# A change to a kernel

A Trainium2 kernel in raw Bass. Each change is traced through the code before it is run; then its result is given, and at the end why.

## The inputs

From the reference program:

~~~python
D_MODEL = 1024
BATCH = 1
SEQ = 512
DEPTH = 2
F32 = jnp.float32
N_MIXERS = 4
N_META = 16
EXPAND = 2
D_INNER = EXPAND * D_MODEL
RMS_EPS = 1e-6
LN_EPS = 1e-5
ROPE_THETA = 10000.0
Q_BLOCK = 128
HY_SHORT = 3
HY_EMB = 33
HY_BANDS = (HY_EMB - 1) // 2
HY_HIDDEN = 64
HY_SHORT_DECAY_PCT = 0.3
HY_LONG_DECAY_PCT = 1.5
HY_DECAY_TARGET = 1e-2
HY_FILTER_EPS = 1e-6
DA_HEAD_DIM = 64
DA_V_DIM = 2 * DA_HEAD_DIM
DA_HEADS = D_INNER // DA_V_DIM
DA_QK = DA_HEADS * 2 * DA_HEAD_DIM
DA_NORM_EPS = 1e-5
GDN_HEAD_DIM = 128
GDN_V_HEADS = D_INNER // GDN_HEAD_DIM
GDN_K_HEADS = GDN_V_HEADS // 2
GDN_QK = GDN_K_HEADS * GDN_HEAD_DIM
GDN_SHORT = 3
GDN_CHUNK = 64
CF_WIDTH = 31
N_A = (DEPTH + 3) // N_MIXERS
N_B = (DEPTH + 2) // N_MIXERS
N_C = (DEPTH + 1) // N_MIXERS
N_D = DEPTH // N_MIXERS
DEPTH_2 = 1
HEAD_DIM = 64
NEG_INF = -1e30
Q_BLOCK_2 = 64
A_HEADS = 8
IDX_HEADS = 8
IDX_DIM = 32
DSA_TOPK_MAX = 256
B_HEADS = 8
B_KV_HEADS = 2
B_GROUP = B_HEADS // B_KV_HEADS
CMP_LEN = 32
def setup_inputs(seed=0):
    out = dict(first_inputs(seed))
    for name, value in second_inputs(seed + 1).items():
        if name != "x":
            out[name + "_2"] = value
    return out
def setup_inputs(seed=0):
    import zlib
    import numpy as np
    out = dict(_drawn_inputs(seed))
    spreads = {}
    factors = {'hy_f_b1': 8.0,
     'hy_f_b2': 6.544,
     'hy_f_b3': 5.294,
     'hy_f_freq': 6.596,
     'da_subln': 3.635,
     'norm_mix_2': 4.785,
     'pe_k_2': 8.0,
     'w1_k_2': 2.672,
     'w2_k_2': 2.895,
     'pe_v_2': 3.696,
     'norm_ffn_2': 2.826,
     'b_group_2': 5.207,
     'b_expert_2': 6.355,
     'norm_final_2': 2.825}
    for name, (base, spread) in spreads.items():
        noise = np.random.default_rng([zlib.crc32(name.encode()), seed]).standard_normal(out[name].shape)
        drawn = base * np.exp(spread * noise) if base else spread * noise
        out[name] = jnp.asarray(drawn.astype(out[name].dtype))
    for name, factor in factors.items():
        out[name] = (out[name] * factor).astype(out[name].dtype)
    return out
~~~

## The kernel

This version passes the check below. Parts that the changes do not touch are left out, as marked.

~~~python
import math
import numpy as np
import concourse.bass as bass
from concourse import mybir
from contextlib import ExitStack
F32 = mybir.dt.float32
F32R = mybir.dt.float32r
I32 = mybir.dt.int32
U32 = mybir.dt.uint32
ALU = mybir.AluOpType
ACT = mybir.ActivationFunctionType
AX = mybir.AxisListType
T = 528
L = 512
NM = 16
D = 1024
# ... lines 17 to 21 left out
EMPTY = 0x4000
NB, NX = 39, 7
# ... lines 24 to 29 left out
        self.handles, self.counts, self.table = {}, {}, {}
    def mark(self, name, *event):
        return self.step(name, event, 1)
    def land(self, name, *event):
        return self.step(name, event, 16)
    def step(self, name, event, by):
        self.counts[name] = self.counts.get(name, 0) + by
        self.table[name, event] = self.counts[name]
# ... lines 38 to 45 left out
    def wait_ge(self, name, *event):
        self.until(name, self.signals.reached(name, event))
    def own(self, name):
        self.until(name, self.signals.counts.get(name, 0))
# ... lines 50 to 54 left out
    def then_inc(self, handle, by):
        return self
# ... lines 57 to 66 left out
def hi_part(e, hi, src, scale=1.0):
    return e.activation(hi, src, ACT.Copy, bias=0.0, scale=scale)
def lo_part(e, lo, src, hi):
    return e.tensor_tensor(lo, src, hi.bitcast(F32), ALU.subtract)
# ... lines 71 to 74 left out
def act(e, out, in_, func, bias=0.0, scale=1.0, accum=None):
    return e.activation(out, in_, func, bias=bias, scale=scale, accum_out=accum)
def ts(e, out, a, s1, s2, op0, op1=None):
    if op1 is None:
        return e.tensor_scalar(out, a, s1, None, op0)
    return e.tensor_scalar(out, a, s1, s2, op0, op1)
def halves(x):
    return x.rearrange("p (a b) -> p a b", a=2)
def wide(x, n):
    return x.unsqueeze(2).broadcast_to([128, x.shape[1], n])
def rows(x, n=4):
    return x.unsqueeze(1).broadcast_to([128, n, x.shape[1]])
# ... lines 87 to 89 left out
def build(nc, stack, I, C, out):
    S = Signals()
    mark, land = S.mark, S.land
    def sb(name, shape, dt, at):
        return nc.alloc_sbuf_tensor_at(name, shape, dt, offset=at, align_bytes=16)
# ... lines 95 to 152 left out
    SLOTS = sorted(range(NB), key=lambda x: (x + 0.5) / 32 if x < 32 else (x - 32 + 0.75) / NX)
# ... lines 154 to 172 left out
    EX, ER, ES = first["gu", 0, 0], 6, 4
# ... lines 174 to 214 left out
    def sync_weights(e, w, last):
        for i in each_chunk("sync", last):
            if gathered(i):
                continue
            raw_free(w, i)
            k, c, pieces = chunks[i]
            dst = raw_of(i).rearrange("p (k c) -> p k c", k=k)
            for where, src in pieces:
                e.dma_start(where(dst), src).then_inc(*land(landing(i), i))
    def gather_weights(e, w, last):
        for i in each_chunk("gather", last):
# ... lines 226 to 229 left out
            dst = raw_of(i).rearrange("p (k c) -> p k c", k=k)
            e.indirect_dma_start(where(dst), None, src, bass.IndirectOffsetOnAxis(index, 0), bounds_check=src.shape[0] - 1,
                                 oob_is_err=False).then_inc(*land(landing(i), i))
    def scalar_weights(e, w, last):
        for i in each_chunk("scalar", last):
            w.wait_ge(landing(i), i)
            if i >= EX + ES:
                w.wait_ge("w.done", i - ES)
            elif i == EX + 3:
                w.wait_ge("ro.pe", "logits")
            elif i == EX + 2:
                w.wait_ge("hnd")
            elif i >= NS and i not in ASIDE:
                w.wait_ge("w.done", next(x for x in range(i - NS, -1, -NS) if x not in ASIDE))
            if i == first["vgw"]:
                all_split(w)
            elif i == first["qi"]:
                w.wait_ge("w.done", DAO + 2)
            elif i == first["ki"]:
                w.wait_ge("dao.act", "sin", 3)
            elif i == first["ka"]:
                w.wait_ge("w.done", DAO + 7)
            if i == DAO:
                rotations_over(w)
            elif i == DAO + 1:
                w.wait_ge("da.vec", "p", 14, 2)
            elif i == DAO + 2:
                w.wait_ge("da.pe", "pv", 15)
            hi_part(e, split_of(i)[0], raw_of(i)).then_inc(*mark("w.hi", i))
    def lo_weights(e, w, engine, last):
        for i in each_chunk(engine, last):
            if lo_by(i)[0] == f"w.lo.{engine}":
                w.wait_ge("w.hi", i)
                if i == DAO:
                    w.wait_ge("da.vec", "p", 14, 3)
                elif i == DAO + 1:
                    w.wait_ge("da.vec", "v", 15)
                hi, lo = split_of(i)
                lo_part(e, lo, raw_of(i), hi).then_inc(*mark(*lo_by(i)))
    at = RING + 8192 * 7
    HN = at
    hn_h, hn_l = (sb(n, [128, 8, T], F32R, HN + 16896 * i) for i, n in enumerate(("hn_h", "hn_l")))
    at += 2 * 16896
    HT = at
    hT = sb("hT", [128, 8, T], F32, at)
    at += 16896
    ident = sb("ident", [128, 128], F32, at)
    ones = sb("ones", [128, 128], F32, at + 512)
    identr = sb("identr", [128, 128], F32R, at + 1024)
    VECN = 400
    vec = sb("vec", [128, VECN], F32, at + 1536)
    at = (at + 1536 + 4 * VECN + 24 + 31) // 32 * 32
    SQ = at
    sq = [sb(f"sq{i}", [128, T], F32, at + 2112 * i) for i in range(2)]
    at += 4224
    FREE = at
    ps = stack.enter_context(nc.psum_tensor("ps", [128, 8, 512], F32))
    bank = [ps[:, i, :] for i in range(8)]
    pairs = [ps[:, 2 * i:2 * i + 2, :] for i in range(4)]
    eps6, eps5 = vec[:, 396:397], vec[:, 397:398]
    hb, mb = vec[:, 332:348], vec[:, 348:396]
# ... lines 291 to 296 left out
    col, V, VPLACE = 0, {}, []
    for name, ap, n in VROWS:
        if col % 128 + n > 128:
            col = (col // 128 + 1) * 128
        V[name] = vec[:, col:col + n]
        VPLACE.append((ap, col // 128, col % 128, n))
        col += n
    VUSED = [max(r + n for _, b, r, n in VPLACE if b == x) for x in range(3)]
# ... lines 305 to 339 stand in the diff
                t = e.transpose(o, xin[j][:, 128 * k:128 * k + 128], ident[:])
            t.then_inc(*mark("in.pe", "x", k))
# ... lines 342 to 408 stand in the diff
                                   ALU.mult).then_inc(*mark(f"{x}.vec", "scaled", k))
            if k % 2 == 0:
                w.wait_ge(f"{x}.vec", "scaled", k)
                e.tensor_tensor(hT[:, k, T - n:T], hT[:, k, T - n:T], y[:, k, :], ALU.add).then_inc(*mark(f"{x}.vec", "h", k))
    def gpsimd_post(e, w, x, y, n):
        for k in range(1, 8, 2):
            w.wait_ge(f"{x}.vec", "scaled", k)
            e.tensor_tensor(hT[:, k, T - n:T], hT[:, k, T - n:T], y[:, k, :], ALU.add).then_inc(*mark(f"{x}.pool", "h", k))
    def added(w, x, k):
        w.wait_ge(f"{x}.pool" if k % 2 else f"{x}.vec", "h", k)
    PH = FREE
# ... lines 420 to 444 stand in the diff
    c1 = [sb(f"c1{i}", [128, T], F32, PH2 + 14848 + 2112 * i) for i in range(3)]
    x1 = [sb(f"x1{i}", [128, T], F32, PH2 + 21184 + 2112 * i) for i in range(2)]
    th = [sb(f"th{i}", [128, T], F32, PH2 + 25408 + 2112 * i) for i in range(2)]
# ... lines 448 to 481 left out
    def pair_free(w, step):
        if step >= 4:
            kind, x, _ = HY[step - 4]
            if kind == "net":
                w.wait_ge("hy.vec", "net", x)
# ... lines 487 to 493 stand in the diff
            if kind == "net":
# ... lines 495 to 498 left out
                for i in range(2):
                    t = e.matmul(pr[0:64, i, 0:265], lhsT=fw[x][:], rhs=src[:, 265 * i:265 * i + 265], start=True, stop=True)
# ... lines 501 to 503 left out
            n = first["hy", j, s]
# ... lines 505 to 514 stand in the diff
            else:
# ... lines 516 to 522 left out
    def scalar_hyena(e, w):
# ... lines 524 to 529 stand in the diff
                if x == 2:
                    first_norm_over(w)
                    w.wait_ge("hy.act", "net", 2)
                    for hi, src in hdn_pieces(slice(0, 64)):
                        hi_part(e, hi, src).then_inc(*mark("hy.act", "hdn"))
# ... lines 535 to 546 left out
            if s < 3:
# ... lines 548 to 553 left out
                act(e, halves(cc[:]), src, ACT.Identity, bias=mb[:, q:q + 1],
                    scale=V["conv_w1"][:, q:q + 1]).then_inc(*mark("hy.act", "evicted", x))
# ... lines 556 to 564 left out
            e.scalar_tensor_tensor(x, y, -c, x, ALU.mult, ALU.add).then_inc(*mark("vec"))
# ... lines 566 to 622 left out
    def sync_hyena(e, w):
        last = first["hyo", 0] - 1
# ... lines 625 to 632 stand in the diff
                    e.dma_start(fv[:, i:i + 1], I["hy_f_" + name].rearrange("a p -> p a")).then_inc(*land("f"))
            if j == 5:
                w.wait_ge("hy.act", "net", 2)
                e.dma_start(mraw0[:].rearrange("p a b c -> p a (b c)"), C["mats"][:, 0:2]).then_inc(*land("m"))
                e.dma_start(mraw2[:].rearrange("p a b c -> p a (b c)"), C["mats"][:, 2:6]).then_inc(*land("m"))
                e.dma_start(tl_raw[:], C["tl"]).then_inc(*land("m"))
                first_norm_over(w)
                sync_w4(e, w, 0)
            for s in (1, 2, 0, 3):
# ... lines 642 to 648 stand in the diff
        w.wait_ge("hy.act", "evicted", (7, 3, 1))
# ... lines 650 to 886 left out
        hi, lo, src = (flh[i], fll[i], fsum[:, i]) if i < 2 else (flx[0:9], flx[0:9], fsum[0:9, i])
# ... lines 888 to 1210 left out
    BLOCKS = ((0, 16), (16, 144), (144, 272), (272, 400), (400, T))
    BLOCKS_OF = ((0, 1, 2), (3, 4))
    A = FREE
# ... lines 1214 to 1309 left out
            e.tensor_tensor(sqa[:, c], sqa[:, c], sq[m % 2][:, c], ALU.add).then_inc(*mark("hyo.vec", "acc", m, i))
# ... lines 1311 to 1350 left out
        e.tensor_tensor(oT[:, k, c], oT[:, k, c], r1[:, c] if z else bank[7][:, 0:272], ALU.mult).then_inc(*mark("n1.vec", "scaled", z, k))
# ... lines 1352 to 1363 left out
    at = A + 32768
# ... lines 1365 to 1458 left out
        width = L if s in (0, 3) else T
        half = width // 2
# ... lines 1461 to 1479 left out
        width, half, a = unit_at(s, i)
# ... lines 1481 to 1626 left out
        width, half, a = unit_at(s, i)
# ... lines 1628 to 1964 left out
        act(e, sq[m % 2][:, c] if m else sqa2[:], dao_out(m, i), ACT.Square).then_inc(*mark("dao.act", "sq", *tile(m, i)))
# ... lines 1966 to 1982 left out
        w.wait_ge("dao.act", "sq", *tile(m, i))
# ... lines 1984 to 1986 left out
            e.tensor_tensor(sqa2[:, c], sqa2[:, c], sq[m % 2][:, c], ALU.add).then_inc(*mark("dao.vec", "acc", *tile(m, i)))
# ... lines 1988 to 1998 left out
                e.tensor_copy(pf[:], pi[:]).then_inc(*mark("vec"))
# ... lines 2000 to 2041 left out
    at = A + 24576
# ... lines 2043 to 2051 left out
    at = A + 29184
# ... lines 2053 to 2063 left out
    at = B
# ... lines 2065 to 2081 left out
    at = B
# ... lines 2083 to 2105 left out
    ROT = {0: (qi_h[:, 0, :], qi_l[:, 0, :], 2, 1.0, None), 1: (qi_h[:, 1, :], qi_l[:, 1, :], 2, 1.0, None),
# ... lines 2107 to 2176 left out
        hi, lo, tab, scale, _ = ROT[rot]
# ... lines 2178 to 2256 left out
        elif x in values_at:
# ... lines 2258 to 2268 left out
        hi, lo = ROT[rot][0:2]
# ... lines 2270 to 2383 left out
        e.tensor_tensor(oT2[:, k, c], oT2[:, k, c], bank[7 - z][:, 0:256], ALU.mult).then_inc(*mark("p1.vec", "scaled", z, k))
# ... lines 2385 to 2475 left out
                    e.scalar_tensor_tensor(tabs_r[:, t, :], tabs[:, t, :], 1.0, rr2[:], ALU.mult, ALU.mult).then_inc(*mark("n2.vec", "table", t))
# ... lines 2477 to 2514 left out
        hi, lo = PT["a" if z == "a" else "b"][2 * (n // 2 % 2) + r]
# ... lines 2516 to 2707 left out
        hi, lo = cT(i)
# ... lines 2709 to 2726 left out
        dst = oaT if z == "a" else obT
# ... lines 2728 to 2796 left out
    at = B + 32768
# ... lines 2798 to 2800 left out
    at = A + 38400
# ... lines 2802 to 3139 left out
    def vector_out2(e, w):
# ... lines 3141 to 3163 left out
        for m in range(8):
            n = first["wo", m // 2]
            lo_weights(e, w, "vec", n + 1)
# ... lines 3167 to 3169 left out
                w.wait_ge("o2.pe", "wo", m)
# ... lines 3171 to 3176 stand in the diff
        for g in range(4):
            lo_weights(e, w, "pool", first["wo", g] + 1)
# ... lines 3179 to 3181 left out
    at = A
    acc = sb("acc", [128, 4, D], F32, at)
# ... lines 3184 to 3187 left out
    ys = [sb(f"ys{i}", [128, D], F32, at + 45056 + 4096 * i) for i in range(2)]
# ... lines 3189 to 3193 left out
    gn = sb("gn", [128, D], F32, at + 4096)
# ... lines 3195 to 3198 left out
    at += 16384
# ... lines 3200 to 3206 stand in the diff
    e32 = sb("e32", [128, 2, 4, 32], F32, at + 2880)
# ... lines 3208 to 3223 stand in the diff
    assert at <= TOP - 96 - 8192 - 4096, at
# ... lines 3225 to 3231 stand in the diff
        e.dma_start(wr[:, :, 4:36], I["w_expert_2"][0].rearrange("(k p) c -> p k c", p=128)).then_inc(*land("ro"))
        e.dma_start(rbias[:, 0:4], I["b_group_2"][0].partition_broadcast(128)).then_inc(*land("ro"))
        e.dma_start(rbias[:, 4:36], I["b_expert_2"][0].partition_broadcast(128)).then_inc(*land("ro"))
        e.dma_start(gf[:], I["norm_final_2"].partition_broadcast(128)).then_inc(*land("ro"))
# ... lines 3236 to 3252 stand in the diff
        return e.matmul(bank[6][0:36, :], lhsT=wr[:, k, :], rhs=hT[:, k, T - L:T], start=(k == 0), stop=(k == 7))
    def tensor_tokens(e, b, j, k):
        return e.transpose(b[:, 128 * (k % 4):128 * (k % 4) + 128], hT[:, k, 16 + 128 * j:144 + 128 * j], ident[:])
    def tensor_router_beside(e, w, m):
        if m < 4:
            return
        j = m - 4
# ... lines 3260 to 3265 stand in the diff
        for k in ((0, 1), (2, 3), (4,), (5,))[j]:
            tensor_logits(e, w, k)
    def tensor_router(e, w):
# ... lines 3269 to 3276 left out
            tensor_tokens(e, bank[j], j, 7).then_inc(*mark("ro.pe", "acc", j, 1))
# ... lines 3278 to 3282 left out
        w.wait_ge("ro.act", "acc", 3, 0)
        w.wait_ge("ro.vec", "sums")
        w.wait_ge("ro.pool", "below")
        w.wait_ge("ro.pool", "zero")
# ... lines 3287 to 3296 stand in the diff
            w.wait_ge("ro.pe", "acc", j, 1)
            act(e, hnt[:, j, 0:512], bank[j], ACT.Square, accum=rs[:, 9, j:j + 1]).then_inc(*mark("ro.act", "sq", j, 1))
        w.wait_ge("ro.vec", "ss")
        act(e, rs[:, 10], rs[:, 9], ACT.Sqrt, bias=eps6, scale=1.0 / D).then_inc(*mark("ro.act", "sqrt"))
# ... lines 3301 to 3309 stand in the diff
        e.tensor_reduce(top, x, AX.X, ALU.max).then_inc(*mark("ro.vec"))
        w.own("ro.vec")
        e.tensor_tensor(d, x, wide(top, n), ALU.subtract).then_inc(*mark("ro.vec"))
        w.own("ro.vec")
        e.scalar_tensor_tensor(eq, d, 0.0, rows(names), ALU.is_ge, ALU.mult).then_inc(*mark("ro.vec"))
# ... lines 3315 to 3317 left out
        if hot is not None:
            e.tensor_tensor(hot, rows(names), wide(idx, n), ALU.is_equal).then_inc(*mark("ro.vec"))
            w.own("ro.vec")
    def vector_router_weights(e, w):
        w.wait_ge("ro")
        for k in range(8):
# ... lines 3324 to 3331 stand in the diff
        e.reciprocal(rs[:, 10], rs[:, 10]).then_inc(*mark("ro.vec", "r"))
        w.own("ro.vec")
        w.wait_ge("ro.pe", "lg")
        e.tensor_tensor(lg[:], bank[7][:, 0:144].rearrange("p (j c) -> p j c", j=4), wide(rs[:, 10], 36), ALU.mult).then_inc(*mark("ro.vec", "lg"))
        w.own("ro.vec")
        e.tensor_tensor(lg[:], lg[:], rows(rbias[:]), ALU.add).then_inc(*mark("ro.vec", "lg"))
        lx = lg[:, :, 4:36]
        vector_first(e, w, lg[:, :, 0:4], 4, iot[:, 0:4], rs[:, 0], e4[:, 0], e4[:, 1], rs[:, 1], None, "group")
        w.wait_ge("ro.act", "exp4")
        e.tensor_reduce(rs[:, 2], e4[:, 0], AX.X, ALU.add).then_inc(*mark("ro.vec"))
        w.own("ro.vec")
        e.reciprocal(rs[:, 2], rs[:, 2]).then_inc(*mark("ro.vec"))
        e.tensor_tensor(e32[:, 0], rows(iot[:, 4:36]), wide(rs[:, 1], 32), ALU.not_equal).then_inc(*mark("ro.vec"))
# ... lines 3345 to 3358 left out
        e.reciprocal(rs[:, 8], rs[:, 8]).then_inc(*mark("ro.vec"))
        w.own("ro.vec")
        e.tensor_tensor(wv[:, 0:4], rs[:, 8], rs[:, 2], ALU.mult).then_inc(*mark("ro.vec"))
# ... lines 3362 to 3369 stand in the diff
        count, x = b[:, 128:160], scan[0][:, 16:48]
        ts(e, x, count, 128.5, None, ALU.is_gt).then_inc(*mark("ro.vec"))
# ... lines 3372 to 3378 left out
        earlier, up_to = scan[1][:, 15:47], scan[1][:, 16:48]
        rk, bef, q1, q3, ex, bl = [ra[:, i] for i in range(6)]
# ... lines 3381 to 3399 left out
        e.tensor_tensor(bl, bl, ex, ALU.subtract).then_inc(*mark("ro.vec"))
        w.own("ro.vec")
        e.tensor_tensor(bl, bl, q1, ALU.mult).then_inc(*mark("ro.vec"))
        w.own("ro.vec")
# ... lines 3404 to 3419 stand in the diff
        e.tensor_reduce(xe[:], f7, AX.X, ALU.add).then_inc(*mark("ro.vec"))
        w.own("ro.vec")
        e.scalar_tensor_tensor(xb[:, :, 0:2], wide(xe[:], 2), 256.0, rows(iot[:, 75:77], NX), ALU.mult, ALU.add).then_inc(*mark("ro.vec"))
        e.scalar_tensor_tensor(xb[:, :, 2:3], wide(xe[:], 1), 128.0, rows(iot[:, 77:78], NX), ALU.mult, ALU.add).then_inc(*mark("ro.vec"))
        w.own("ro.vec")
        e.tensor_copy(slot_rows[:], xb[:, :, 0:3]).then_inc(*mark("ro.vec", "slot_rows"))
        lo_weights(e, w, "vec", EX + ES - 1)
    def gpsimd_router(e, w):
        w.wait_ge("o2.vec", "merged", 7)
        e.memset(ohs[:, 4], 0.0).then_inc(*mark("ro.pool", "zero"))
# ... lines 3430 to 3447 stand in the diff
        if n >= 4:
            w.wait_ge("mo.pe", "x", n - 4, 1)
        else:
            w.wait_ge("ro.pool", "xg")
        e.indirect_dma_start(xg[n % 4][:], None, hnd, bass.IndirectOffsetOnAxis(tok[:, SLOTS[n]:SLOTS[n] + 1], 0), bounds_check=L - 1,
                             oob_is_err=False).then_inc(*land(f"mo.x{n % 4}", n))
    def gpsimd_scatter(e, w, n):
        w.wait_ge("mo.act", "y", n, 0)
        w.wait_ge("mo.act", "y", n, 1)
        e.indirect_dma_start(yd, bass.IndirectOffsetOnAxis(dst[:, SLOTS[n]:SLOTS[n] + 1], 0), ys[n % 2][:], None, bounds_check=2 * L - 1,
                             oob_is_err=False).then_inc(*land(f"mo.y{n % 2}", n))
# ... lines 3459 to 3539 left out
    def scalar_down(e, w, n):
        scalar_weights(e, w, first["dn", n] + 2)
        for g in range(2):
            if g:
                w.wait_ge("w.done", first["dn", n])
            else:
# ... lines 3546 to 3553 stand in the diff
                sync_weights(e, w, first["gu", n, 1] + ER)
            if n:
# ... lines 3556 to 3562 stand in the diff
                tensor_gate_up(e, w, n)
            if n + 1 < NB:
                tensor_turn_x(e, w, n + 1)
            if n:
                tensor_down(e, w, n - 1)
# ... lines 3568 to 3573 stand in the diff
                scalar_gate_up(e, w, n)
            if n + 1 < NB:
# ... lines 3576 to 3628 left out
            e.tensor_tensor(f[:, 0, :], f[:, 0, :], f[:, 1, :], ALU.add).then_inc(*mark("fin.vec", "pair", j))
# ... lines 3630 to 3684 left out
    def gpsimd(e, w):
# ... lines 3686 to 3697 left out
        gpsimd_router(e, w)
# ... lines 3699 to 3705 stand in the diff
        tensor_da(e, w)
# ... lines 3707 to 3716 left out
        upcoming.update(sync=0, gather=0, scalar=0, vec=0, pool=0, choose=0)
    begin()
    for engine in (sync, scalar, vector, gpsimd, tensor):
        engine(Dry(), Waits(Dry(), S))
    for name in S.counts:
        S.handles[name] = stack.enter_context(nc.semaphore("s_" + name.replace(".", "_")))
# ... lines 3723 to 3729 left out
def constants():
# ... lines 3731 to 3739 left out
    lo, hi = math.log(1e-2) / 1.5, math.log(1e-2) / 0.3
    deltas = np.abs(np.linspace(lo, hi, E, dtype=np.float32))
    decay = np.exp(-t * deltas[None, :]).astype(np.float32)
    both = np.zeros((2, 265, E), np.float32)
    both[0] = decay[0:265]
# ... lines 3745 to 3792 left out
    c["fr"] = np.stack([np.tile(inv64, 4), np.tile(np.concatenate([-one32, one32]), 2), np.tile(inv32, 8),
                        np.tile(np.concatenate([-one16, one16]), 4)], axis=1).astype(np.float32)
    q = np.arange(512)
    n = np.arange(32)
    ok = (16 * n[None, :] + 31 <= q[:, None]) & (n[None, :] < 31)
    c["cmask"] = np.ascontiguousarray(ok.reshape(4, 128, 32).transpose(1, 0, 2)).astype(np.float32)
    e = np.arange(32)
# ... lines 3800 to 3806 stand in the diff
         "da_lambda", "da_subln", "da_w_out", "positions_2", "norm_mix_2", "w_in_2", "pe_k_2", "w1_k_2", "w2_k_2",
         "pe_v_2", "w1_v_2", "w2_v_2", "w_br_a_2", "w_br_b_2", "w_out_2", "norm_ffn_2", "w_group_2", "b_group_2",
         "w_expert_2", "b_expert_2", "w_gate_up_2", "w_down_2", "norm_final_2"]
def kernel(**inputs):
# ... lines 3811 to 3813 left out
    arrays, I, C = {}, {}, {}
    for name in _USED:
        a = np.ascontiguousarray(inputs[name])
        arrays["in_" + name] = a
        I[name] = nc.dram_tensor("in_" + name, a.shape, mybir.dt.from_np(a.dtype), kind="ExternalInput").ap()
    for name, a in constants().items():
        a = np.ascontiguousarray(a)
        arrays["c_" + name] = a
        C[name] = nc.dram_tensor("c_" + name, a.shape, mybir.dt.from_np(a.dtype), kind="ExternalInput").ap()
# ... lines 3823 to 3826 left out
~~~

## The check

Each version is built for the chip and then run in the instruction-level simulator with its race detector on. The run must end, and the outputs must be finite and agree with the reference within bounds. A version can fail by a data race, a semaphore race, a deadlock, NaN or inf, wrong values, a read of memory that it has not written, or a refusal by the build. The simulator fills memory that was never written with NaN and refuses most reads of bytes that still belong to an earlier tile.

## Change 1, to the kernel above

~~~diff
--- before.py
+++ after.py
@@ -305,35 +305,54 @@
     hkeep = nc.dram_tensor("hkeep", (128, 8 * T), F32).ap()
     xin = [sb(f"xin{i}", [128, D], F32, FREE + 4096 * i) for i in range(5)]
     vst = [sb(f"vst{i}", [128, 128], F32, FREE + 20480 + 512 * i) for i in range(3)]
+    xsq = [sb(f"xsq{i}", [128, D], F32, FREE + 22016 + 4096 * i) for i in range(5)]
+    rc = sb("rc", [128, 5], F32, FREE + 67584)
     def sync_inputs(e, w):
+        e.dma_start(xin[4][0:16, :], I["meta"]).then_inc(*land("x0"))
         for j in range(4):
-            e.dma_start(xin[j][:], I["x"][0, 128 * j:128 * j + 128, :]).then_inc(*land("x"))
-        e.dma_start(xin[4][0:16, :], I["meta"]).then_inc(*land("x"))
+            e.dma_start(xin[j][:], I["x"][0, 128 * j:128 * j + 128, :]).then_inc(*land(f"x{j + 1}"))
+        sync_weights(e, w, 0)
         for ap, b, r, n in VPLACE:
             e.dma_start(vst[b][r:r + n, :], ap.rearrange("(k p) -> k p", p=128)).then_inc(*land("v"))
         sync_weights(e, w, 2)
     def gpsimd_inputs(e, w):
         e.memset(ident[:], 0.0).then_inc(*mark("in.pool", "zero"))
+        e.memset(eps6, 1e-6).then_inc(*mark("in.pool", "eps"))
+        e.memset(rc[:, 0:1], 1.0).then_inc(*mark("in.pool", "rc"))
         e.memset(ones[:], 1.0).then_inc(*mark("in.pool", "ones"))
         w.wait_ge("in.pool", "zero")
         e.affine_select(out=ident[:], in_=ident[:], compare_op=ALU.not_equal, fill=1.0, base=0, pattern=[[-1, 128]],
                         channel_multiplier=1).then_inc(*mark("in.pool", "ident"))
-        e.memset(eps6, 1e-6).then_inc(*mark("in.pool", "eps"))
         e.memset(eps5, 1e-5).then_inc(*mark("in.pool", "eps"))
-    def tensor_inputs(e, w):
-        w.wait_ge("in.pool", "ident")
+    def vectors_at(b):
+        return pairs[3][:, b % 2, (264, 264, 392)[b]:(264, 264, 392)[b] + VUSED[b]]
+    def tensor_vectors(e, w):
         w.wait_ge("v")
         for b in range(3):
             n = VUSED[b]
-            e.transpose(bank[b][:, 0:n], vst[b][0:n, :], ident[0:n, 0:n]).then_inc(*mark("in.pe", "vec", b))
-        w.wait_ge("x")
+            t = e.transpose(vectors_at(b), vst[b][0:n, :], ident[0:n, 0:n])
+        t.then_inc(*mark("in.pe", "vec"))
+    def tensor_factors(e, w):
+        w.wait_ge("n0.vec", "r")
+        for j, (a, b) in enumerate(BLOCKS):
+            for i in range(2):
+                c, d = max(a, 264 * i), min(b, 264 * i + 264)
+                if c < d:
+                    t = e.matmul(pairs[3][:, i, c - 264 * i:d - 264 * i], lhsT=rc[:, j:j + 1].broadcast_to([128, 128]),
+                                 rhs=ident[:, c - a:d - a], start=True, stop=True)
+        t.then_inc(*mark("n0.pe", "r"))
+    def tensor_inputs(e, w):
+        w.wait_ge("in.pool", "ident")
+        for j in range(5):
+            w.wait_ge(f"x{j}")
         for k in range(8):
-            pr = pairs[k % 4]
-            if k < 2:
-                w.wait_ge("in.vec", "vec", k + 1)
-            if k >= 4:
-                w.wait_ge("in.act", "x", k - 4)
-                w.wait_ge("in.vec", "x", k - 4)
+            pr = pairs[k % 3]
+            if k == 4:
+                tensor_factors(e, w)
+            elif k == 5:
+                tensor_vectors(e, w)
+            if k >= 3:
+                w.wait_ge("in.vec", "x", k - 3)
             e.transpose(pr[:, 0, 0:16], xin[4][0:16, 128 * k:128 * k + 128], ident[0:16, 0:16])
             for j in range(4):
                 o = pr[:, 0, 16 + 128 * j:144 + 128 * j] if j < 3 else pr[:, 1, 0:128]
@@ -342,67 +361,38 @@
     def scalar_inputs(e, w):
         w.wait_ge("in.pool", "ident")
         hi_part(e, identr[:], ident[:]).then_inc(*mark("in.act", "identr"))
-        for k in range(8):
-            w.wait_ge("in.pe", "x", k)
-            act(e, hT[:, k, 0:400], pairs[k % 4][:, 0, 0:400], ACT.Copy).then_inc(*mark("in.act", "x", k))
-    def vector_inputs(e, w):
+        w.wait_ge("in.pool", "rc")
+        act(e, rc[:, 4:5], eps6, ACT.Sqrt).then_inc(*mark("in.act", "table"))
+        w.wait_ge("in.act", "table")
+        for j in range(5):
+            n = 128 if j else 16
+            w.wait_ge(f"x{j}")
+            act(e, xsq[j][0:n, :], xin[j - 1 if j else 4][0:n, :], ACT.Square, accum=rc[0:n, j:j + 1]).then_inc(*mark("n0.act", "sq"))
+        w.own("n0.act")
+        act(e, rc[:], rc[:], ACT.Sqrt, bias=eps6, scale=1.0 / D).then_inc(*mark("n0.act", "sqrt"))
+    def vector_vectors(e, w):
+        w.wait_ge("in.pe", "vec")
         for b in range(3):
             n = VUSED[b]
-            w.wait_ge("in.pe", "vec", b)
-            e.tensor_copy(vec[:, 128 * b:128 * b + n], bank[b][:, 0:n]).then_inc(*mark("in.vec", "vec", b))
-        w.own("in.vec")
+            e.tensor_copy(vec[:, 128 * b:128 * b + n], vectors_at(b)).then_inc(*mark("in.vec", "vec"))
+    def vector_biases(e, w):
         ts(e, hb, V["b_in"][:, 48:64], 0.5, None, ALU.mult).then_inc(*mark("in.vec", "hb"))
         e.tensor_tensor(mb, V["conv_w1"], V["b_in"][:, 0:48], ALU.mult).then_inc(*mark("in.vec", "mb0"))
         w.wait_ge("in.vec", "mb0")
         e.tensor_tensor(mb, mb, V["conv_b"], ALU.add).then_inc(*mark("in.vec", "mb"))
-        for k in range(8):
-            w.wait_ge("in.pe", "x", k)
-            e.tensor_copy(hT[:, k, 400:528], pairs[k % 4][:, 1, 0:128]).then_inc(*mark("in.vec", "x", k))
-    def scalar_rstd(e, w, x, src, n, width, eps, r, banks, ready):
-        for k in range(width):
-            ready(w, k)
-            if k >= 2:
-                w.wait_ge(f"{x}.pe", "sq", k - 2)
-            act(e, sq[k % 2][:, 0:n], src(k), ACT.Square).then_inc(*mark(f"{x}.act", "sq", k))
-        w.wait_ge("in.pool", "eps")
-        w.wait_ge(f"{x}.pe", "sq", width - 1)
-        half = n // 2 if n > 512 else n
-        for i in range(n // half):
-            act(e, r[:, half * i:half * i + half], banks[i][:, 0:half], ACT.Sqrt, bias=eps,
-                scale=1.0 / (128 * width)).then_inc(*mark(f"{x}.act", "sqrt"))
-    def tensor_rstd(e, w, x, n, width, banks):
-        half = n // 2 if n > 512 else n
-        w.wait_ge("in.pool", "ones")
-        for k in range(width):
-            w.wait_ge(f"{x}.act", "sq", k)
-            for i in range(n // half):
-                t = e.matmul(banks[i][:, 0:half], lhsT=ones[:], rhs=sq[k % 2][:, half * i:half * i + half],
-                             start=(k == 0), stop=(k == width - 1))
-            t.then_inc(*mark(f"{x}.pe", "sq", k))
-    def vector_rstd(e, w, x, r):
-        w.wait_ge(f"{x}.act", "sqrt")
-        e.reciprocal(r, r).then_inc(*mark(f"{x}.vec", "r"))
-        w.wait_ge(f"{x}.vec", "r")
-    def scalar_norm(e, w, x, n, tmp):
-        for k in range(8):
-            w.wait_ge(f"{x}.vec", "scaled", k)
-            hi_part(e, hn_h[:, k, 0:n], tmp[k % 2][:, 0:n]).then_inc(*mark(f"{x}.act", "hi", k))
-    def vector_norm(e, w, x, src, g, n, tmp, r):
-        for k in range(8):
-            if k >= 2:
-                w.wait_ge(f"{x}.act", "hi", k - 2)
-                normed(w, x, k - 2)
-            e.scalar_tensor_tensor(tmp[k % 2][:, 0:n], src(k), g[:, k:k + 1], r[:, 0:n], ALU.mult,
-                                   ALU.mult).then_inc(*mark(f"{x}.vec", "scaled", k))
-            if k % 2:
-                w.wait_ge(f"{x}.act", "hi", k)
-                lo_part(e, hn_l[:, k, 0:n], tmp[1][:, 0:n], hn_h[:, k, 0:n]).then_inc(*mark(f"{x}.vec", "lo", k))
-    def gpsimd_norm(e, w, x, n, tmp):
-        for k in range(0, 8, 2):
-            w.wait_ge(f"{x}.act", "hi", k)
-            lo_part(e, hn_l[:, k, 0:n], tmp[0][:, 0:n], hn_h[:, k, 0:n]).then_inc(*mark(f"{x}.pool", "lo", k))
-    def normed(w, x, k):
-        w.wait_ge(f"{x}.vec" if k % 2 else f"{x}.pool", "lo", k)
+    def vector_x(e, w, k):
+        w.wait_ge("in.pe", "x", k)
+        e.tensor_copy(hT[:, k, 0:400], pairs[k % 3][:, 0, 0:400]).then_inc(*mark("in.vec", "xa", k))
+        e.tensor_copy(hT[:, k, 400:528], pairs[k % 3][:, 1, 0:128]).then_inc(*mark("in.vec", "x", k))
+    def vector_inputs(e, w):
+        for k in range(3):
+            vector_x(e, w, k)
+        w.wait_ge("n0.act", "sqrt")
+        e.reciprocal(rc[:], rc[:]).then_inc(*mark("n0.vec", "r"))
+        vector_x(e, w, 3)
+        vector_x(e, w, 4)
+        vector_vectors(e, w)
+        vector_x(e, w, 5)
     def vector_post(e, w, x, y, g, n, r):
         for k in range(8):
             e.scalar_tensor_tensor(y[:, k, :], y[:, k, :], g[:, k:k + 1], r[:, 0:n], ALU.mult,
@@ -420,25 +410,46 @@
     vv = sb("vv", [128, 16, T], F32, PH)
     gg = sb("gg", [128, 16, T], F32, PH + 33792)
     PH2 = PH + 67584
-    r0 = sb("r0", [128, T], F32, PH2)
-    ntmp = [sb(f"ntmp{i}", [128, T], F32, PH2 + 2112 * (i + 1)) for i in range(2)]
     def x_there(w, k):
-        w.wait_ge("in.act", "x", k)
-        w.wait_ge("in.vec", "x", k)
+        w.wait_ge("in.vec" if k < 6 else "in.act", "x", k)
+    def normed(w, k):
+        w.wait_ge("n0.vec", "lo", k)
+    def scaled_in(k):
+        return pairs[2 - k % 2][:, :, 0:264]
     def scalar_norm0(e, w):
-        scalar_rstd(e, w, "n0", lambda k: hT[:, k, :], T, 8, eps6, r0, bank[6:8], x_there)
-        scalar_norm(e, w, "n0", T, ntmp)
-    def tensor_norm0(e, w):
-        x_there(w, 7)
-        tensor_rstd(e, w, "n0", T, 8, bank[6:8])
+        scalar_weights(e, w, 0)
+        for k in (6, 7):
+            w.wait_ge("in.pe", "x", k)
+            act(e, hT[:, k, 0:400], pairs[k % 3][:, 0, 0:400], ACT.Copy).then_inc(*mark("in.act", "xa", k))
+            act(e, hT[:, k, 400:528], pairs[k % 3][:, 1, 0:128], ACT.Copy).then_inc(*mark("in.act", "x", k))
+        for k in range(8):
+            w.wait_ge("n0.vec", "scaled", k)
+            hi_part(e, halves(hn_h[:, k, :]), scaled_in(k)).then_inc(*mark("n0.act", "hi", k))
+    def vector_scaled(e, w, k):
+        if k == 0:
+            w.wait_ge("n0.pe", "r")
+            w.wait_ge("in.vec", "vec")
+        if k >= 2:
+            w.wait_ge("n0.act", "hi", k - 2)
+            normed(w, k - 2)
+        if k < 2:
+            x_there(w, 5 + 2 * k)
+        x_there(w, k)
+        e.scalar_tensor_tensor(scaled_in(k), halves(hT[:, k, :]), V["pre0"][:, k:k + 1], pairs[3][:, :, 0:264], ALU.mult,
+                               ALU.mult).then_inc(*mark("n0.vec", "scaled", k))
     def vector_norm0(e, w):
-        w.own("in.vec")
-        x_there(w, 7)
-        vector_rstd(e, w, "n0", r0[:])
-        vector_norm(e, w, "n0", lambda k: hT[:, k, :], V["pre0"], T, ntmp, r0)
+        vector_scaled(e, w, 0)
+        vector_scaled(e, w, 1)
+        for k in range(8):
+            w.wait_ge("n0.act", "hi", k)
+            lo_part(e, halves(hn_l[:, k, :]), scaled_in(k), halves(hn_h[:, k, :])).then_inc(*mark("n0.vec", "lo", k))
+            if k + 2 < 8:
+                vector_scaled(e, w, k + 2)
+        vector_biases(e, w)
     def gpsimd_norm0(e, w):
-        gpsimd_norm(e, w, "n0", T, ntmp)
+        lo_weights(e, w, "pool", 0)
     def sync_norm0(e, w):
+        x_there(w, 5)
         x_there(w, 7)
         e.dma_start(hkeep, hT[:].rearrange("p k t -> p (k t)")).then_inc(*land("keep", "out"))
     ub = [sb(f"ub{i}", [128, T + 2], F32, PH2 + 6336 + 2128 * i) for i in range(4)]
@@ -487,7 +498,6 @@
             else:
                 w.wait_ge("hy.act", "evicted", x)
     def tensor_hyena(e, w):
-        w.wait_ge("n0.act", "sqrt")
         for kind, x, step in HY:
             pr = pairs[step % 4]
             pair_free(w, step)
@@ -505,10 +515,10 @@
             wh, wl = parts(n)
             c = slice(128 * h, 128 * h + 128)
             w.wait_ge(*lo_by(n))
-            for i in range(2):
-                a, b = 264 * i, 264 * i + 264
-                for k in range(8):
-                    normed(w, "n0", k)
+            for k in range(8):
+                normed(w, k)
+                for i in range(2):
+                    a, b = 264 * i, 264 * i + 264
                     t = mm3(e, pr[:, i, 0:264], (wh[:, k, c], wl[:, k, c]), (hn_h[:, k, a:b], hn_l[:, k, a:b]), k == 0, k == 7)
             if h:
                 t.then_inc(*mark("w.done", n))
@@ -524,6 +534,7 @@
         last = first["hyo", 0] - 1
         for kind, x, step in HY:
             pr = pairs[step % 4]
+            w.wait_ge("in.vec", "mb")
             if kind == "net":
                 w.wait_ge("hy.vec", "angle", x)
                 act(e, hid0[:, 0:530], fa[:], ACT.Sin).then_inc(*mark("hy.act", "net", x))
@@ -625,8 +636,8 @@
         for j in range(8):
             if j == 0:
                 w.wait_ge("keep", "out")
-                normed(w, "n0", 6)
-                normed(w, "n0", 7)
+                normed(w, 6)
+                normed(w, 7)
                 for d, src in [(zT, C["zT"])] + [(fw[i], I[f"hy_f_w{i + 1}"][0]) for i in range(3)]:
                     e.dma_start(d[:], src).then_inc(*land("f"))
                 for i, name in enumerate(("b1", "b2", "b3", "freq")):
@@ -642,7 +653,7 @@
                 sync_weights(e, w, min(first["hy", j, s] + 3, last))
     def first_norm_over(w):
         for k in range(8):
-            normed(w, "n0", k)
+            normed(w, k)
     def hyena_over(w):
         w.wait_ge("hy.pool", "vv", (7, 2, 1))
         w.wait_ge("hy.vec", "done", (7, 3, 1))
@@ -3171,6 +3182,8 @@
             e.tensor_tensor(hT[:, m, T - L:T], hT[:, m, T - L:T], bank[m % 4], ALU.add).then_inc(*mark("o2.vec", "h", m))
             if m == 2:
                 vector_router_weights(e, w)
+            elif m >= 4:
+                vector_gains(e, w, m - 4, 0)
     def gpsimd_out2(e, w):
         for i in range(16):
             lo_weights(e, w, "pool", first["br", "ab"[i // 8], i % 8 // 4] + 1)
@@ -3200,7 +3213,7 @@
     wr = sb("wr", [128, 8, 36], F32, at)
     rbias = sb("rbias", [128, 36], F32, at + 1152)
     iot = sb("iot", [128, 78], F32, at + 1296)
-    code = sb("code", [128, 8], I32, at + 1632)
+    code = sb("code", [128, 8], F32, at + 1632)
     below = sb("below", [128, 128], F32, at + 1664)
     lg = sb("lg", [128, 4, 36], F32, at + 2176)
     e4 = sb("e4", [128, 2, 4, 4], F32, at + 2752)
@@ -3208,16 +3221,19 @@
     oh = sb("oh", [128, 2, 4, 32], F32, at + 3904)
     rs = sb("rs", [128, 12, 4], F32, at + 5440)
     ra = sb("ra", [128, 8, 8], F32, at + 6144)
-    pos = sb("pos", [128, 8], U32, at + 6400)
-    pair = sb("pair", [128, 8, 2], F32, at + 6432)
     xb = sb("xb", [128, NX, 8], F32, at + 6496)
     xe = sb("xe", [128, NX], F32, at + 6720)
-    tq = sb("tq", [128, NB, 2], F32, at + 6752)
+    tq = sb("tq", [128, NB], F32, at + 6752)
+    iota = sb("iota", [128, 128], F32, at - 4480)
+    hot39 = sb("hot39", [128, 8, NB], F32, A + 45056)
+    what = sb("what", [128, 8, 2, NB], F32, A + 45056 + 1248)
+    place = sb("place", [128, 8, 128], F32, A + 45056 + 3744)
     tok = sb("tok", [128, NB], U32, at + 7072)
     dst = sb("dst", [128, NB], U32, at + 7232)
     at += 7392
     assert at <= TOP - 96, at
     hnt = sb("hnt", [128, 4, D], F32, HN)
+    hg = sb("hg", [128, 4, D], F32, A + 28672)
     for i in range(ER):
         ex_raw.append(raw[(EX + i) % NR] if i < NR else
                       sb(f"ex_raw{i}", [128, 2048], F32, (HN + 16896, HN + 25088, TOP - 96 - 8192)[i - NR]))
@@ -3225,7 +3241,7 @@
     for i in range(ES):
         ex_hi.append(whi[(EX + i) % NS] if i < NS else sb(f"ex_hi{i}", [128, 2048], F32R, (HN, HT)[i - NS]))
         ex_lo.append(wlo[(EX + i) % NS] if i < NS else sb(f"ex_lo{i}", [128, 2048], F32R, (HN, HT)[i - NS] + 8192))
-    hnd, yd, td = (nc.dram_tensor(n, s, F32).ap() for n, s in (("hnd", (L, D)), ("yd", (2 * L, D)), ("td", (128 * NB, 2))))
+    hnd, yd = (nc.dram_tensor(n, s, F32).ap() for n, s in (("hnd", (L, D)), ("yd", (2 * L, D))))
     wv = ra[:, 6]
     def sync_router_inputs(e, w):
         e.dma_start(wr[:, :, 0:4], I["w_group_2"][0].rearrange("(k p) c -> p k c", p=128)).then_inc(*land("ro"))
@@ -3236,17 +3252,13 @@
         e.dma_start(gn[:], I["norm_ffn_2"][0].partition_broadcast(128)).then_inc(*land("ro"))
         e.dma_start(iot[:], C["iot"]).then_inc(*land("ro"))
         e.dma_start(code[:], C["code"]).then_inc(*land("ro"))
+        e.dma_start(iota[:], C["iota"].partition_broadcast(128)).then_inc(*land("ro"))
     def sync_router(e, w):
         mix_over(w)
         sync_weights(e, w, EX + ER - 1)
-        w.wait_ge("ro.pool", "empty")
-        e.dma_start(td.rearrange("(p b) c -> p (b c)", p=128), tq[:].rearrange("p b c -> p (b c)")).then_inc(*land("table", "empty"))
         for j in range(4):
-            w.wait_ge("ro.vec", "hnt", j)
+            w.wait_ge("ro.act", "hnt", j)
             e.dma_start(hnd[128 * j:128 * j + 128, :], hnt[:, j, :]).then_inc(*land("hnd"))
-        w.wait_ge("slots")
-        w.wait_ge("table", "empty")
-        e.dma_start(tq[:].rearrange("p b c -> p (b c)"), td.rearrange("(p b) c -> p (b c)", p=128)).then_inc(*land("table", "back"))
     def tensor_logits(e, w, k):
         w.wait_ge("o2.vec", "h", k)
         w.wait_ge("ro.vec", "wr", k)
@@ -3260,6 +3272,7 @@
         w.wait_ge("o2.vec", "h", 3)
         if j >= 2:
             w.wait_ge("ro.act", "acc", j - 2, 0)
+            w.wait_ge("ro.vec", "gains", j - 2, 0)
         for k in range(4):
             t = tensor_tokens(e, bank[4 + j % 2], j, k)
         t.then_inc(*mark("ro.pe", "acc", j, 0))
@@ -3287,10 +3300,19 @@
         o = bank[5][:, 0:160]
         e.matmul(o, lhsT=below[:], rhs=ohs[:].rearrange("p a b -> p (a b)"), start=True, stop=False)
         e.matmul(o, lhsT=ones[:], rhs=osum[:].rearrange("p a b -> p (a b)"), start=False, stop=True).then_inc(*mark("ro.pe", "rank"))
+        w.wait_ge("ro.vec", "place")
+        w.wait_ge("ro.vec", "what")
+        for i in range(8):
+            t = e.matmul(bank[6][:, 0:2 * NB], lhsT=place[:, i], rhs=what[:, i].rearrange("p a b -> p (a b)"), start=(i == 0), stop=(i == 7))
+        t.then_inc(*mark("ro.pe", "table"))
     def scalar_tokens(e, w, j):
         w.wait_ge("ro.pe", "acc", j, 0)
         act(e, ys[j // 2][:, 512 * (j % 2):512 * (j % 2) + 512], bank[4 + j % 2], ACT.Square, accum=rs[:, 8, j:j + 1]).then_inc(*mark("ro.act", "sq", j, 0))
         act(e, acc[:, j, 0:512], bank[4 + j % 2], ACT.Copy).then_inc(*mark("ro.act", "acc", j, 0))
+    def vector_gains(e, w, j, g):
+        w.wait_ge("ro.pe", "acc", j, g)
+        e.tensor_tensor(hg[:, j, 512 * g:512 * g + 512], bank[j] if g else bank[4 + j % 2], gn[:, 512 * g:512 * g + 512],
+                        ALU.mult).then_inc(*mark("ro.vec", "gains", j, g))
     def scalar_router(e, w):
         mix_over(w)
         for j in range(4):
@@ -3301,9 +3323,12 @@
         w.wait_ge("ro.vec", "group")
         act(e, e4[:, 0], e4[:, 0], ACT.Exp).then_inc(*mark("ro.act", "exp4"))
         for j in range(4):
-            act(e, acc[:, j, 512:1024], bank[j], ACT.Copy).then_inc(*mark("ro.act", "acc", j, 1))
+            w.wait_ge("ro.vec", "gains", j, 1)
+            act(e, hnt[:, j, :], hg[:, j, :], ACT.Copy, scale=rs[:, 10, j:j + 1]).then_inc(*mark("ro.act", "hnt", j))
         w.wait_ge("ro.vec", "gap")
         act(e, rs[:, 7], rs[:, 7], ACT.Exp).then_inc(*mark("ro.act", "gap"))
+        for j in range(4):
+            act(e, acc[:, j, 512:1024], bank[j], ACT.Copy).then_inc(*mark("ro.act", "acc", j, 1))
         scalar_weights(e, w, EX + ES - 1)
     def vector_first(e, w, x, n, names, top, d, eq, idx, hot, event):
         w.own("ro.vec")
@@ -3324,8 +3349,12 @@
             ts(e, wr[:, k, :], wr[:, k, :], V["ffn"][:, k:k + 1], None, ALU.mult).then_inc(*mark("ro.vec", "wr", k))
     def vector_router(e, w):
         mix_over(w)
+        for j in range(2):
+            vector_gains(e, w, j, 1)
         w.wait_ge("ro.pe", "logits")
         e.tensor_copy(lgs[0:36, :], bank[6][0:36, :]).then_inc(*mark("ro.vec", "lgs"))
+        for j in range(2, 4):
+            vector_gains(e, w, j, 1)
         w.wait_ge("ro.act", "sq", 3, 1)
         e.tensor_tensor(rs[:, 9], rs[:, 9], rs[:, 8], ALU.add).then_inc(*mark("ro.vec", "ss"))
         w.wait_ge("ro.act", "sqrt")
@@ -3362,8 +3391,6 @@
         w.own("ro.vec")
         e.tensor_tensor(wv[:, 4:8], rs[:, 7], wv[:, 0:4], ALU.mult).then_inc(*mark("ro.vec"))
         w.own("ro.vec")
-        e.tensor_copy(pair[:, :, 1], wv).then_inc(*mark("ro.vec"))
-        e.tensor_copy(pair[:, :, 0].bitcast(I32), code[:]).then_inc(*mark("ro.vec", "pair"))
         b = bank[5]
         w.wait_ge("ro.pe", "rank")
         w.wait_ge("ro.pool", "zero")
@@ -3404,16 +3431,18 @@
         e.tensor_tensor(bl, bl, ex, ALU.add).then_inc(*mark("ro.vec"))
         e.scalar_tensor_tensor(rk, q3, -128.0, rk, ALU.mult, ALU.add).then_inc(*mark("ro.vec"))
         w.own("ro.vec")
-        e.scalar_tensor_tensor(bl, rk, float(NB), bl, ALU.mult, ALU.add).then_inc(*mark("ro.vec"))
+        e.tensor_tensor(place[:], rows(iota[:, 0:128], 8), wide(rk, 128), ALU.is_equal).then_inc(*mark("ro.vec", "place"))
+        e.tensor_tensor(hot39[:], rows(iota[:, 0:NB], 8), wide(bl, NB), ALU.is_equal).then_inc(*mark("ro.vec"))
         w.own("ro.vec")
-        e.tensor_copy(pos[:], bl).then_inc(*mark("ro.vec", "pos"))
-        for j in range(4):
-            w.wait_ge("ro.act", "acc", j, 1)
-            e.scalar_tensor_tensor(hnt[:, j, :], acc[:, j, :], rs[:, 10, j:j + 1], gn[:], ALU.mult, ALU.mult).then_inc(*mark("ro.vec", "hnt", j))
-        lo_weights(e, w, "vec", EX + 2)
-        w.wait_ge("table", "back")
-        e.tensor_copy(dst[:], tq[:, :, 0].bitcast(U32)).then_inc(*mark("ro.vec", "slots"))
-        ts(e, tok[:], tq[:, :, 0].bitcast(U32), EMPTY + L - 1, None, ALU.bitwise_and).then_inc(*mark("ro.vec", "slots"))
+        e.tensor_tensor(what[:, :, 0], hot39[:], wide(code[:], NB), ALU.mult).then_inc(*mark("ro.vec", "what"))
+        e.tensor_tensor(what[:, :, 1], hot39[:], wide(wv, NB), ALU.mult).then_inc(*mark("ro.vec", "what"))
+        lo_weights(e, w, "vec", EX + 1)
+        w.wait_ge("ro.pe", "table")
+        table = bank[6][:, 0:2 * NB]
+        ts(e, dst[:], table[:, 0:NB], float(EMPTY), None, ALU.add).then_inc(*mark("ro.vec", "slots"))
+        w.own("ro.vec")
+        ts(e, tok[:], dst[:], EMPTY + L - 1, None, ALU.bitwise_and).then_inc(*mark("ro.vec", "slots"))
+        e.tensor_copy(tq[:], table[:, NB:2 * NB]).then_inc(*mark("ro.vec", "shares"))
         f7 = prod[:, 256:480].rearrange("p (b e) -> p b e", b=NX)
         e.tensor_tensor(f7, rows(up_to, NX), wide(iot[:, 68:75], 32), ALU.is_le).then_inc(*mark("ro.vec"))
         w.own("ro.vec")
@@ -3430,18 +3459,10 @@
         e.memset(osum[:, 0], 0.0).then_inc(*mark("ro.pool", "zero"))
         for x in scan:
             e.memset(x[:, 0:16], 0.0).then_inc(*mark("ro.pool", "zero"))
-        e.memset(tq[:, :, 0].bitcast(I32), EMPTY).then_inc(*mark("ro.pool", "empty"))
-        e.memset(tq[:, :, 1], 0.0).then_inc(*mark("ro.pool", "empty"))
         e.affine_select(out=below[:], in_=ones[:], compare_op=ALU.is_ge, fill=0.0, base=-1, pattern=[[1, 128]],
                         channel_multiplier=-1).then_inc(*mark("ro.pool", "below"))
         for x in xg:
             e.memset(x[:], 0.0).then_inc(*mark("ro.pool", "xg"))
-        w.wait_ge("ro.vec", "pos")
-        w.wait_ge("ro.vec", "pair")
-        w.wait_ge("table", "empty")
-        for i in range(8):
-            e.indirect_dma_start(td, bass.IndirectOffsetOnAxis(pos[:, i:i + 1], 0), pair[:, i, :], None,
-                                 bounds_check=128 * NB - 1, oob_is_err=False).then_inc(*land("slots"))
     def gpsimd_fetch(e, w, n):
         w.wait_ge("ro.vec", "slots")
         w.wait_ge("hnd")
@@ -3546,8 +3567,8 @@
                 w.wait_ge("mo.pe", "y", n)
             if n >= 2:
                 w.wait_ge(f"mo.y{n % 2}", n - 2)
-            w.wait_ge("table", "back")
-            act(e, ys[n % 2][:, 512 * g:512 * g + 512], bank[6 + g], ACT.Copy, scale=tq[:, SLOTS[n], 1:2]).then_inc(*mark("mo.act", "y", n, g))
+            w.wait_ge("ro.vec", "shares")
+            act(e, ys[n % 2][:, 512 * g:512 * g + 512], bank[6 + g], ACT.Copy, scale=tq[:, SLOTS[n]:SLOTS[n] + 1]).then_inc(*mark("mo.act", "y", n, g))
     def sync_moe(e, w):
         for n in range(NB + 1):
             if n < NB:
@@ -3556,7 +3577,6 @@
                 sync_weights(e, w, first["dn", n - 1] + ER)
     def tensor_moe(e, w):
         w.wait_ge("ro.act", "acc", 3, 1)
-        w.wait_ge("ro.vec", "pos")
         tensor_turn_x(e, w, 0)
         for n in range(NB + 1):
             if n < NB:
@@ -3568,6 +3588,7 @@
             if n < NB:
                 tensor_turn_a(e, w, n)
     def scalar_moe(e, w):
+        w.wait_ge("ro.act", "hnt", 3)
         scalar_turn_x(e, w, 0)
         for n in range(NB + 1):
             if n < NB:
@@ -3699,7 +3720,6 @@
         gpsimd_moe(e, w)
     def tensor(e, w):
         tensor_inputs(e, w)
-        tensor_norm0(e, w)
         tensor_hyena(e, w)
         tensor_conv(e, w)
         tensor_hyo(e, w)
@@ -3800,7 +3820,8 @@
     iot = np.concatenate([np.arange(4) - 8, e // 8 - 8, e - 64, np.arange(7)]).astype(np.float32)
     p = np.arange(128)[:, None]
     c["iot"] = np.concatenate([np.tile(iot, (128, 1)), np.concatenate([2 * p, 2 * p + 1, p], axis=1)], axis=1).astype(np.float32)
-    c["code"] = (128 * np.arange(8)[None, :] + p).astype(np.int32)
+    c["code"] = (128 * np.arange(8)[None, :] + p - EMPTY).astype(np.float32)
+    c["iota"] = np.arange(128, dtype=np.float32)
     return c
 _USED = ["x", "meta", "norm_pre", "norm_post", "hy_w_in", "hy_b_in", "hy_conv_w", "hy_conv_b", "hy_f_w1", "hy_f_b1",
          "hy_f_w2", "hy_f_b2", "hy_f_w3", "hy_f_b3", "hy_f_w4", "hy_f_freq", "hy_skip", "hy_w_out", "da_w_in",
~~~

### Trace

**Step 1, hunks in order.**
- Inputs: `xsq`, `rc` new; semaphores `x0`..`x4` replace `x`; pairs used modulo 3; `pairs[3]` (banks 6, 7) takes factors and vectors.
- Norm 0: `rstd`/`norm` helpers, `r0`, `ntmp` removed; scaled values go into pairs 2 and 1; Vector does every `lo`.
- Hyena: the `n0.act sqrt` wait dropped; k becomes the outer loop; Scalar waits `in.vec mb`.
- `out2`/router: `vector_gains` into `hg`; Scalar makes `hnt`; `code` becomes F32; `pos`, `pair`, `td` removed; `iota`, `hot39`, `what`, `place` added; a table matmul goes into bank 6; `tq` becomes [128, NB].
- MoE: a wait renamed `shares`, one on `hnt` added, the one on `pos` dropped; constants changed.

**Step 2, rc.** `rc` sits at FREE+67584. Pool writes `zero`, `eps`, `rc`, so the `rc` wait is a count of 3 and covers `eps6`. Is any cell of `rc` unwritten before Sqrt reads all of it? Column 0 is memset to 1.0 and rows 0:16 get the meta sums; columns 1 to 4 get 128 rows each. `w.own("n0.act")` waits for all five. The early Sqrt into column 4 is followed by `w.wait_ge("in.act", "table")`. All cells are written and finite.

**Step 3, factors.** Output column n is the sum over p of rc[p, j]·ident[p, c-a+n], which is rc[c-a+n, j]. j=0: columns 0:16, meta. j=2: (144, 272) splits into 144:264 in bank 6 and 264:272 in bank 7 with ident 120:128. j=4: 400:528 goes to bank 7, 136:264. That covers 528 columns. `xin[j - 1 if j else 4]` matches the block order. Every matmul has `start=True` and none accumulates, so clearing bits harms nothing. Vectors use 264:392 in both banks and from 392 in bank 6; since `hb` starts at 332, VUSED[2] is at most 76, ending by 468, under 512.

**Step 4, a cycle in the inputs?** PE k=0,1,2 run; k=3 waits Vector x 0; k=4 waits `n0.vec r`, which needs x 0 to 2 and Scalar's sqrt, neither needing PE k=4. k=5 waits `v`, then x 2. Vector takes x 3, x 4, the vectors, x 5. PE k=6 waits x 3, k=7 waits x 4. Scalar copies 6 and 7 after `scalar_weights(e, w, 0)`, whose landing comes from `sync_weights(e, w, 0)`, issued before it. Whether chunk 0 could be gathered is in left-out lines. No cycle in the printed ones.

**Step 5, pairs reused by the norm.** scaled 0 writes pair 2, last read as x 5: `x_there(w, 5 + 2 * k)` gives 5. scaled 1 writes pair 1, last read by Scalar as x 7: k=1 gives 7. scaled 2 waits hi 0 and lo 0; scaled 7 waits hi 5 and lo 5. lo k waits hi k, so Scalar and Vector do not read one pair together there. `scalar_tensor_tensor` has one PSUM tensor input (`pairs[3]`), `hT` is SBUF and the output is fp32. The Trainium skill's PSUM page allows one such input for Vector and 4-byte writes.

**Step 6, the dropped hyena wait.** Can PE overwrite a pair in use? If step 0 is a projection, it writes pair 0 after `normed(w, 0)`; lo 0 follows scaled 1, which waited for Scalar x 7, hence x 6 from pair 0. It ends with lo 7, so steps 1 to 3 are free. If it is a net, its inputs are loaded after `normed(w, 7)`; its wait for them is left out. Banks differ for i=0 and i=1, so alternating groups is legal. `mb` is marked last on `in.vec`, so Scalar's wait covers `hb` and `vec`. The `hkeep` DMA waits x 5 on Vector and x 7 on Scalar: all eight columns.

**Step 7, gains.** m=4 to 7 take j=0 to 3, group 0, from bank 4+j%2. `gn` landed at m=2 through `w.wait_ge("ro")`. For j=2, PE waits `acc 0 0` and `gains 0 0` before rewriting bank 4. Deadlock? gains 0 needs only PE's m=4 work. Bank 5 for the rank is rewritten after `ro.vec sums`, behind gains 3 on Vector.
Scalar's Square of the same bank waits only for the same PE event, so ScalarE and VectorE may read bank 4 at once; the group-1 reads of `bank[j]` do the same. The PSUM page warns that on silicon even two reads in one bank and quadrant collide. By bytes, two reads do not conflict. Whether this simulator's detector counts read against read is not shown; this stays open.

**Step 8, hg.** It occupies A+28672 to A+45056. The positions of `xg` and the turned tiles are left out, so overlap with Pool's `xg` memset cannot be settled. The added `w.wait_ge("ro.act", "hnt", 3)` in `scalar_moe` orders Scalar's later writes behind the `hg` reads. `hnt` uses `rs[:, 10]` after `group`, behind the reciprocal.

**Step 9, the table.** `hot39` 1248 + `what` 2496 + `place` 4096 = 7840 bytes from A+45056; the two `ys` tiles take 8192 if their base is A. Their Square dumps precede `ss` through `sq 3 1`, so Vector's writes follow. out[p, b] sums place·what: row rk, column bl, matching the old index rk·39+bl. An empty slot gives 0+16384=EMPTY; a filled one gives code-16384+16384, exact in fp32. `tok` masks with 16895: 16384 stays out of bounds, codes up to 1023 reduce to the token. `wv` is ra[:, 6], untouched by `ra[:, 0:6]`. `w.own` stands before `what` and before `tok`.

**Step 10, bank 6 and waits.** The table matmul follows `place`, behind the `lgs` read. `tensor_down(0)` rewrites bank 6; is the `shares` read done? `shares` comes after `slots`, so the gather alone does not order it. Vector's later `lo_weights(..., EX + ES - 1)` and MoE work stand between, but the closing wait is in left-out lines. `lo_weights(EX + 1)` before the table wait needs no `hnd`; EX+2 does, and is taken later. No printed wait on `pos`, `pair`, `slots` or `table` as a semaphore remains.

**Step 11, weighing.** Arithmetic, waits and shapes close in the printed code. The riskiest new access is Vector's gain read of a bank Scalar also reads, where only PE reuse is closed, by `w.wait_ge("ro.vec", "gains", j - 2, 0)`; next are `hg`'s hidden neighbours and bank 6. If it fails, a data race is the likely form. The forecast is a pass.

Verdict before the run: it passes the check (chance of passing: 69 in 100).

### Result

The version failed with a data race.

~~~text
PsumBankConflict: PSUM bank conflict (core 0): Activation READ(ps) and the earlier DVE READ(ps) both use PSUM bank 4, partitions 0-31, and nothing orders them: the earlier instruction is DVE instruction #2175 and engine Activation is only synchronized with DVE instructions through #2172.
Prior Instruction I-9281 : DVE TensorTensor wait:S[s_ro_pe]>=1 out=[dt.float32@hg_358_set:[[4096, 128], [1, 512]]] in=[dt.float32@ps_set+2048:[[4096, 128], [1, 512]], dt.float32@gn_330_set:[[1024, 128], [1, 512]]] op=AluOpType.mult  update:S[s_ro_vec]++1
Current Instruction I-4236 : ACT Activation wait:S[s_ro_pe]>=1 out=[dt.float32@ys0_321_set:[[1024, 128], [1, 512]], dt.float32@rs_346_set+32:[[48, 128], [1, 1]]] in=[dt.float32@ps_set+2048:[[4096, 128], [1, 512]], 0, 1, 0] func=ActivationFunctionType.Square  update:S[s_ro_act]++1
~~~

## Trying a fix

Step 7 left this fault open. DVE #2175, `vector_gains` for `j` 0, group 0, reads bank 4; the Activation Square in `scalar_tokens` reads it too. Both wait only for `s_ro_pe` at 1, while Activation knows DVE through #2172. Group 1 repeats it on `bank[j]`. Each pair needs order: group 0 can read `acc`, group 1 can follow `sq`.

~~~diff
--- before.py
+++ after.py
@@ -3183,6 +3183,4 @@
             if m == 2:
                 vector_router_weights(e, w)
-            elif m >= 4:
-                vector_gains(e, w, m - 4, 0)
     def gpsimd_out2(e, w):
         for i in range(16):
@@ -3273,5 +3271,4 @@
         if j >= 2:
             w.wait_ge("ro.act", "acc", j - 2, 0)
-            w.wait_ge("ro.vec", "gains", j - 2, 0)
         for k in range(4):
             t = tensor_tokens(e, bank[4 + j % 2], j, k)
@@ -3311,6 +3308,6 @@
         act(e, acc[:, j, 0:512], bank[4 + j % 2], ACT.Copy).then_inc(*mark("ro.act", "acc", j, 0))
     def vector_gains(e, w, j, g):
-        w.wait_ge("ro.pe", "acc", j, g)
-        e.tensor_tensor(hg[:, j, 512 * g:512 * g + 512], bank[j] if g else bank[4 + j % 2], gn[:, 512 * g:512 * g + 512],
+        w.wait_ge("ro.act", "sq" if g else "acc", j, g)
+        e.tensor_tensor(hg[:, j, 512 * g:512 * g + 512], bank[j] if g else acc[:, j, 0:512], gn[:, 512 * g:512 * g + 512],
                         ALU.mult).then_inc(*mark("ro.vec", "gains", j, g))
     def scalar_router(e, w):
@@ -3351,9 +3348,11 @@
         mix_over(w)
         for j in range(2):
-            vector_gains(e, w, j, 1)
+            for g in range(2):
+                vector_gains(e, w, j, g)
         w.wait_ge("ro.pe", "logits")
         e.tensor_copy(lgs[0:36, :], bank[6][0:36, :]).then_inc(*mark("ro.vec", "lgs"))
         for j in range(2, 4):
-            vector_gains(e, w, j, 1)
+            for g in range(2):
+                vector_gains(e, w, j, g)
         w.wait_ge("ro.act", "sq", 3, 1)
         e.tensor_tensor(rs[:, 9], rs[:, 9], rs[:, 8], ALU.add).then_inc(*mark("ro.vec", "ss"))
~~~

Vector no longer reads banks 4 and 5 for gains, so the TensorE wait on group 0 goes too. Group 1 follows Scalar's Square, and the later Copies already follow `gains`. Both groups precede the `gains j 1` count that `hnt` awaits. The waits need only Scalar work before `ss`, so a new cycle is unlikely. Hidden neighbours of `hg` and the late reads of bank 6 remain the main risks. Chance of passing: 73 in 100.

The patched version passed the check.

The run confirms that Scalar and Vector no longer meet in the gain banks; the patched version was not run on a chip. The patch cures the fault. It gives up the group-0 gains beside `wo`: they move to `vector_router` and read `acc`, so TensorE's wait on them goes safely. The group-1 pair on `bank[j]` was never reported, and no run tested its wait on `sq` alone.

## Why change 1 failed

The deciding rule is on the Trainium skill's PSUM page: two engines that access one bank and 32-partition quadrant at the same time conflict, two reads included, so something must order them. It measured ScalarE and VectorE reads raising `PSUM_COLLISION` on every execute, mostly with wrong data, so an overlap would be a real fault on a chip. Before the change Vector made `hnt` from `acc` in SBUF, after `w.wait_ge("ro.act", "acc", j, 1)`, and did not read these banks for the gains.

The trace in hindsight. Step 7 found the exact pair, "ScalarE and VectorE may read bank 4 at once", and cited the page that calls it a collision. It then set this aside with "By bytes, two reads do not conflict" and left it open, although that page gives the rule by bank and quadrant.

The printed code sufficed: the only printed wait on group-0 `gains` is PE's at j >= 2, before it rewrites the bank, and a wait there cannot separate the first two readers.

Step 11 then forecast a pass with an unclosed collision as its riskiest access. Its "Arithmetic, waits and shapes close in the printed code" was false for the waits. It named a data race as the likely form of failure but still forecast a pass.

Step 8 (`hg`'s neighbours) and step 10 (bank 6 after `shares`) left doubts rather than faults. The patched version keeps `hg`'s place, though it writes group 0 later, and leaves the bank 6 reads alone; it passed the check.

To carry over. When a change gives VectorE a read of a PSUM bank that ScalarE also reads, look for waits that order the two accesses, directly or through another engine. A shared wait on the PE producer does not order them, and on trn2 two reads in one bank and quadrant collide when they overlap in time.
